# A change to a kernel

A Trainium2 kernel in raw Bass. Each change is traced through the code before it is run; then its result is given, and at the end why.

## The inputs

From the reference program:

~~~python
D_MODEL = 1024
BATCH = 1
SEQ = 256
DEPTH = 2
N_MIXERS = 2
NORM_EPS = 1e-6
GDN_K_HEADS = 8
GDN_V_HEADS = 16
GDN_HEAD_K = 128
GDN_HEAD_V = 128
GDN_CONV = 4
GDN_CHUNK = 64
GDN_QK = GDN_K_HEADS * GDN_HEAD_K
GDN_V = GDN_V_HEADS * GDN_HEAD_V
GDN_CONV_DIM = 2 * GDN_QK + GDN_V
GDN_PROJ = GDN_CONV_DIM + GDN_V + 2 * GDN_V_HEADS
SC_WIDTH = 2 * D_MODEL
SC_CONV = 3
SC_PROJ = 4 * SC_WIDTH
N_GDN_LAYERS = (DEPTH + 1) // 2
N_SC_LAYERS = DEPTH // 2
DEPTH_2 = 1
RET_HEADS = D_MODEL // 256
RET_QK_DIM = D_MODEL
RET_V_DIM = 2 * D_MODEL
RET_HEAD_QK = RET_QK_DIM // RET_HEADS
RET_HEAD_V = RET_V_DIM // RET_HEADS
RET_CHUNK = 128
ROPE_BASE = 10000.0
GN_EPS = 1e-5
CONV_DIM = D_MODEL
CONV_WIDTH = 31
LN_EPS = 1e-5
RMS_EPS = 1e-6
IN_SPLITS = (RET_QK_DIM, RET_QK_DIM, RET_V_DIM, RET_V_DIM, CONV_DIM, CONV_DIM, CONV_DIM, D_MODEL, D_MODEL)
IN_WIDTH = sum(IN_SPLITS)
_drawn_inputs = setup_inputs
def setup_inputs(seed=0):
    out = dict(first_inputs(seed))
    for name, value in second_inputs(seed + 1).items():
        if name != "x":
            out[name + "_2"] = value
    return out
def setup_inputs(seed=0):
    import zlib
    import numpy as np
    out = dict(_drawn_inputs(seed))
    spreads = {}
    factors = {'b_ada_2': 4.65,
     'pre_norm_g_2': 8.0,
     'conv_b_2': 23.637,
     'conv_ln_g_2': 8.0,
     'conv_ln_b_2': 42.948,
     'post_norm_g_2': 8.0}
    for name, (base, spread) in spreads.items():
        noise = np.random.default_rng([zlib.crc32(name.encode()), seed]).standard_normal(out[name].shape)
        drawn = base * np.exp(spread * noise) if base else spread * noise
        out[name] = __import__('jax').numpy.asarray(drawn.astype(out[name].dtype))
    for name, factor in factors.items():
        out[name] = (out[name] * factor).astype(out[name].dtype)
    return out
~~~

## The kernel

This version passes the check below. Parts that the changes do not touch are left out, as marked.

~~~python
import math
from contextlib import ExitStack
import numpy as np
import concourse.bass as bass
from concourse import mybir
F32 = mybir.dt.float32
F32R = mybir.dt.float32r
I32 = mybir.dt.int32
ACT = mybir.ActivationFunctionType
ALU = mybir.AluOpType
AX_X = mybir.AxisListType.X
P = 128
SEQ = 256
NT = SEQ // P
D = 1024
KT = D // P
# ... lines 17 to 25 left out
SCW = 2 * D
# ... lines 27 to 37 left out
GROUPS = [(0, 0), (1, 0), (0, 1), (1, 1), (2, 0), (3, 0), (2, 1), (3, 1)]
STAGE1 = [4, 6, 8, 10]
ROUNDS = STAGE1[-1] + 8
OUT_FROM = ROUNDS - 6
Z_AHEAD = 7
OUT_SPLITS = [(0, 0, 1), (2, 1, 0), (OUT_FROM, 1, 1), (OUT_FROM + 3, 2, 0), (OUT_FROM + 4, 2, 1), (OUT_FROM + 5, 3, 0)]
CC = 256
RING = 4
# ... lines 46 to 52 stand in the diff
OUT_PIECES = 2
HANDED = [name for before, name in zip(ORDER, ORDER[1:]) if READ_BY[name] != READ_BY[before]]
FIRST = {}
COUNT = dict(PHASES)
_g = 0
for _n, _c in PHASES:
    FIRST[_n] = _g
# ... lines 60 to 62 left out
assert COUNT["sc_in"] == 4 * KT
# ... lines 64 to 69 left out
def build(nc, x_in, pre_norm_w, post_norm_w, gdn_w_in, gdn_conv_w, gdn_A_log, gdn_dt_bias, gdn_norm_w, gdn_w_out,
# ... lines 71 to 73 left out
    with ctx:
        def sem(name):
            return ctx.enter_context(nc.semaphore(name))
# ... lines 77 to 91 left out
        K = 1024
# ... lines 93 to 96 left out
        x = new("x", [P, NT, D])
# ... lines 98 to 101 left out
        ada = [at(f"ada{s}", o_ar + (44 + 4 * s) * K, [P, D]) for s in range(ADA)]
        ada_sum = at("ada_sum", o_ar + 32 * K, [P, ADA, D])
# ... lines 104 to 106 left out
        row = at("row", o_row, [P, D])
# ... lines 108 to 121 left out
        ss, ms, part, rstd, yss = new("ss", [P, 4]), new("ms", [P, 4]), new("part", [P, 4]), new("rstd", [P, 4]), new("yss", [P, NT, D // CW2])
# ... lines 123 to 125 left out
        xn = at("xn", o_ar, [P, NT, D])
        hx = at("hx", o_ar + 8 * K, [P, KT, SEQ])
        junk = at("junk", o_ar + 8 * K, [P, NT, D])
# ... lines 129 to 144 left out
        S = [qkvT[:, 0:VH, 0:P], S1[:, :, :]]
# ... lines 146 to 168 left out
        vt = at("vt", o_q + 16 * K, [P, NT, 2 * D])
        o_t = o_q + 32 * K
        st = at("st", o_t, [P, RH, 3 * P])
        glu, rp1, rp2 = (at(n, o_t + 2 * s * K, [P, 2, SEQ]) for s, n in enumerate(("glu", "rp1", "rp2")))
# ... lines 173 to 185 left out
        psum = ctx.enter_context(nc.psum_tensor("psum", [P, 8, 512], F32))
        def bank(b, inner=SEQ):
# ... lines 188 to 190 left out
        half_done = sem("half_done")
        bank_free = sem("bank_free")
        ada_ready = [sem(f"ada_ready{s}") for s in range(ADA)]
        ada_used = sem("ada_used")
        x_loaded = [sem(f"x_loaded{t}") for t in range(NT)]
        vecs_loaded, small_loaded, ba_loaded, rope_loaded = (
            sem(n) for n in ("vecs_loaded", "small_loaded", "ba_loaded", "rope_loaded"))
        row_loaded, decay_loaded, cleared, padded = (
            sem(n) for n in ("row_loaded", "decay_loaded", "cleared", "padded"))
        small_turned, small_ready = sem("small_turned"), sem("small_ready")
        pre_ss, pre_rstd, xn_ready = sem("pre_ss"), sem("pre_rstd"), sem("xn_ready")
        turned, hx_ready, hhi_ready, h_ready = (
            sem(n) for n in ("turned", "hx_ready", "hhi_ready", "h_ready"))
        y_ready, post_rstd = sem("y_ready"), sem("post_rstd")
        x_ready = sem("x_ready")
        out_done = sem("out_done")
        y_squared, first_done = sem("y_squared"), sem("first_done")
        post_std, pre_std, ln_rstd, o_std, gn_std = (
            sem(n) for n in ("post_std", "pre_std", "ln_rstd", "o_std", "gn_std"))
# ... lines 210 to 256 left out
        block = ctx.enter_context(nc.Block())
# ... lines 258 to 280 left out
        def _(sp):
# ... lines 282 to 290 left out
            def phase(name, where, with_ada=False, start=0, of=cols):
                g0 = FIRST[name]
                def step(i):
                    for j in range(4):
# ... lines 295 to 297 left out
                        if with_ada and j < ADA:
                            if not isinstance(i, int):
                                sp.wait_ge(ada_used, i * ADA + (j + 1))
                            sp.dma_start(ada[j][:, :], w_ada_2[0][bass.ds(i * P, P), j * D:(j + 1) * D]).then_inc(ada_ready[j], 16)
# ... lines 302 to 309 left out
            def load_x(t):
                sp.dma_start(x[:, t, :], x_in[0, t * P:(t + 1) * P, :]).then_inc(x_loaded[t], 16)
# ... lines 312 to 392 left out
            sp.dma_start(row[:, :], post_norm_w[0:1, :].to_broadcast([P, D])).then_inc(row_loaded, 16)
            phase("gdn_out", four_pieces(gdn_w_out[0]), start=1, of=wide_cols)
            sp.wait_ge(y_op_ready, KT)
            phase("sc_in", lambda i, j: (sc_w_in[0], 0, i * CC + (0, 2 * SCW, SCW, 3 * SCW)[j]), with_ada=True)
            sp.wait_ge(x_ready, NT * OUT_PIECES)
            sp.dma_start(row[:, :], post_norm_w[1:2, :].to_broadcast([P, D])).then_inc(row_loaded, 16)
            sp.dma_start(decay[:, :, :], decays).then_inc(decay_loaded, 16)
            sp.dma_start(pos_i[:, :], positions_2.to_broadcast([P, SEQ])).then_inc(rope_loaded, 16)
            phase("sc_out", four_pieces(sc_w_out[0]), of=wide_cols)
            win = w_in_2[0]
            o_k, o_v, o_zr, o_uv, o_ug, o_zc, o_g = 0, 2 * D, 4 * D, 6 * D, 7 * D, 8 * D, 9 * D
            phase("glu", lambda i, j: (win, 0, i * 512 + ((o_uv if j % 2 else o_ug) + j // 2 * CC)))
            sp.wait_ge(x_ready, 2 * NT * OUT_PIECES)
            sp.dma_start(row[:, :], post_norm_g_2[0:1, :].to_broadcast([P, D])).then_inc(row_loaded, 16)
            phase("qk", lambda i, j: (win, 0, i * 1024 + (o_k + j * CC)))
            phase("v", two_pieces(win, o_v), of=wide_cols)
            phase("zret", two_pieces(win, o_zr), of=wide_cols)
            phase("zconv", lambda i, j: (win, 0, o_zc + j * CC))
            phase("gates", lambda i, j: (win, 0, i * 1024 + (o_g + j * CC)))
            phase("ret_out", two_halves(w_ret_out_2[0]))
            phase("conv_out", lambda i, j: (w_conv_out_2[0], 0, j * CC))
            phase("w_out", two_pieces(w_out_2[0], 0), of=wide_cols)
            for t in range(NT):
                for q in range(OUT_PIECES):
                    c = slice(q * D // OUT_PIECES, (q + 1) * D // OUT_PIECES)
                    sp.wait_ge(x_ready, (2 * NT + t) * OUT_PIECES + q + 1)
                    sp.dma_start(out[0, t * P:(t + 1) * P, c], x[:, t, c]).then_inc(out_done, 16)
            sp.wait_ge(out_done, 16 * NT * OUT_PIECES)
        VECS, SMALL = 16 * 9, 16 * 5
        @block.tensor
        def _(pe):
# ... lines 424 to 427 left out
            def chunk(i, g0, j, b, a_hi, a_lo, k0, channels, part, operand=None):
                o = bank(b)
                if part is None:
                    pe.wait_ge(bank_free, i * 4 + (g0 + j + 1))
                elif part == 0:
                    pe.wait_ge(bank_free, i * 4 + (g0 + j + 2))
                for h in range(2):
                    s = j % 2 * 2 + h
                    pe.wait_ge(lo_ready, i * 8 + (2 * (g0 + j) + h + 1))
                    for m in range(2):
                        mine = slice(m * P, (m + 1) * P)
                        for k in range(KH2):
# ... lines 440 to 443 left out
                            first = m == 0 and h == 0 and k == 0 and part != 1
                            last = h == 1 and k == KH2 - 1 and part != 0
# ... lines 446 to 449 left out
                    mm.then_inc(half_done, 1)
            def chunk_apart(i, g0, j, operand=None):
                pe.wait_ge(bank_free, i * 4 + (g0 + j + 1))
                for h in range(2):
                    s = j % 2 * 2 + h
                    pe.wait_ge(lo_ready, i * 8 + (2 * (g0 + j) + h + 1))
                    for m in range(2):
                        o, mine = psum[:, 2 * j + m, :], slice(m * P, (m + 1) * P)
# ... lines 458 to 463 left out
                    mm.then_inc(half_done, 1)
            def wide_piece(g, h, m, b, a_hi, a_lo, k, start, stop):
                s, mine = g % 2 * 2 + h, slice(m * P, (m + 1) * P)
# ... lines 467 to 471 left out
            def wide_half(g, h, b, a_hi, a_lo, k, start, stop, operand=None):
# ... lines 473 to 477 left out
                mm.then_inc(half_done, 1)
            def wide_last(g, b, a_hi, a_lo, k, operand=None):
                for m in range(NT):
                    for h in range(2):
# ... lines 482 to 486 left out
                        if m:
                            mm.then_inc(half_done, 1)
                        elif h:
                            mm.then_inc(first_done, 1)
            def wide_phase(name, a_hi, a_lo, operand=None, beside=None, upto=None):
                g0 = FIRST[name]
                for c in range(upto or COUNT[name]):
                    g = g0 + c
                    if c % 2 == 0:
                        pe.wait_ge(bank_free, g + 2)
                    if name == ORDER[-1] and c == COUNT[name] - 1:
# ... lines 498 to 504 left out
            def wide_deep(name, a_hi, a_lo, operand, start=0):
                g0 = FIRST[name]
                for c in range(start, COUNT[name]):
                    if c % 4 == 0:
                        pe.wait_ge(bank_free, g0 + c // 2 + 2)
                    if c == COUNT[name] - 1:
                        wide_last(g0 + c, c // 4 * 2, a_hi, a_lo, c % 4 * KH2)
                        return
                    for h in range(2):
# ... lines 514 to 520 stand in the diff
                def step(i, i_beside=None):
                    for j in range(4):
                        if name == "sc_in":
                            chunk_apart(i, g0, j, operand if j == 0 else None)
                        elif deep:
                            chunk(i, g0, j, j // 2, a_hi, a_lo, j % 2 * KT, channels, j % 2, operand if j == 1 else None)
                        else:
# ... lines 528 to 532 left out
                if beside is not None:
                    for i in range(COUNT[name] // 4):
                        step(i)
                elif loop_beside is not None:
                    n = COUNT[name] // 4
# ... lines 538 to 541 left out
                else:
                    loop(pe, COUNT[name] // 4, step)
# ... lines 544 to 546 left out
            def pre_norm(n, fill=(0, 0)):
                for t in range(NT):
                    keep_clock(fill[t])
                    for k in range(KT):
                        if k % KH2 == 0:
                            pe.wait_ge(xn_ready, (NT * n + t) * 2 + k // KH2 + 1)
                        mm = pe.transpose(bank(4 + k // 2, P)[:, k % 2 * NT + t, :], xn[:, t, k * P:(k + 1) * P], ident)
# ... lines 554 to 580 left out
            def keys_by_queries(p, c):
                n, cs = NT * p + c, slice(c * P, (c + 1) * P)
# ... lines 583 to 624 left out
            def beside_z(c):
# ... lines 626 to 634 left out
                if 1 <= c < 5:
                    pe.wait_ge(qkv_ready, COUNT["qkv"])
# ... lines 637 to 650 left out
            def level5_w(n):
                p, c = GROUPS[n]
                if n == 0:
                    pe.wait_ge(bank_free, 4 + FIRST["z"] + Z_AHEAD - 1)
# ... lines 655 to 696 left out
            def apply(p, stage):
                b0, b1 = (bank(b - 2 * (p % 2), P) for b in (6, 7))
# ... lines 699 to 702 left out
                if stage == 1:
                    pe.wait_ge(s6_ready, GROUPS.index((p, 0)) + 1)
# ... lines 705 to 707 left out
                    if p == 1:
                        pe.wait_ge(bank_free, 4 + FIRST["gdn_out"])
# ... lines 710 to 726 left out
                if stage == 4:
                    pe.wait_ge(s6_ready, GROUPS.index((p, 1)) + 1)
# ... lines 729 to 745 left out
            for r in range(ROUNDS):
                if r < 8:
                    level5_w(r)
                if r < 4:
# ... lines 750 to 752 left out
                    if m:
                        mm.then_inc(half_done, 1)
# ... lines 755 to 766 left out
                if r >= OUT_FROM:
                    c, h = (r - OUT_FROM) // 2, (r - OUT_FROM) % 2
                    wide_half(FIRST["gdn_out"] + c, h, 0, yT_hi, yT_lo, c * KH2, c == 0, False, (y_op_ready, 0))
            wide_deep("gdn_out", yT_hi, yT_lo, (y_op_ready, 0), start=(ROUNDS - OUT_FROM) // 2)
            pe.wait_ge(bank_free, 4 + FIRST["gdn_out"] + 4)
            pre_norm(1, (4, 3))
            keep_clock(1)
            phase("sc_in", hT_hi, hT_lo, True, operand=(h_ready, KT // 2))
            wide_deep("sc_out", yT_hi, yT_lo, (y_op_ready, KT))
            pe.wait_ge(ada_used, ADA * (KT + 1))
            pe.wait_ge(bank_free, 4 + FIRST["sc_out"] + 4)
# ... lines 778 to 793 left out
            phase("glu", hT_hi, hT_lo, True, operand=(h_ready, KT), beside=gate_rows)
            phase("qk", hT_hi, hT_lo, True)
            def scores(c):
                if c == 0:
                    pe.wait_ge(rp_step, 2 * RH)
                if c < RH:
                    b = psum[:, 4 + c, :]
                    for o, keys, queries in ((b[:, 0:SEQ], slice(0, P), slice(0, SEQ)), (b[:, SEQ:SEQ + P], slice(P, SEQ), slice(P, SEQ))):
# ... lines 802 to 805 left out
            def weighted_sums(c):
# ... lines 807 to 810 left out
                vh = slice(h * RDV, (h + 1) * RDV)
# ... lines 812 to 816 left out
            wide_phase("zret", hT_hi, hT_lo, beside=weighted_sums)
# ... lines 818 to 827 left out
            phase("zconv", hT_hi, hT_lo, True, beside=turn_two)
            phase("gates", hT_hi, hT_lo, True)
            def layer_norm(c):
# ... lines 831 to 838 left out
                if c == 2:
# ... lines 840 to 842 left out
                    for n, part in enumerate(rest):
                        mm = pe.matmul(psum[:, 7, 0:SEQ], ones, part, start=(n == 0), stop=(n == len(rest) - 1))
# ... lines 845 to 847 left out
            wide_phase("w_out", hT_hi, hT_lo, operand=(mop_ready, 0))
        @block.scalar
        def _(act):
            def split_hi(g0, i, j, h):
# ... lines 852 to 856 left out
                act.wait_ge(half_done, i * 8 + (2 * (g0 + j) + h + 1))
# ... lines 858 to 861 left out
            def chunks(name, each=None, unroll=False, ahead=0, held=0, upto=None):
                g0 = FIRST[name]
                def step(i):
                    for j in range(4 if upto is None else min(4, upto - 4 * i)):
                        if not unroll or ahead <= 4 * i + j < COUNT[name] - held:
                            split_ahead(g0, i, j)
                        elif held and 4 * i + j == COUNT[name] - 1:
                            split_hi(g0, i, j + 1, 1)
                        if j == 0 and name in HANDED and READ_BY[name] == "act":
                            act.wait_ge(bank_free, 4 + g0)
                        if each is not None:
                            each(i, j, i * 8 + (2 * (g0 + j) + 6))
                if unroll:
                    for i in range(COUNT[name] // 4):
# ... lines 876 to 897 stand in the diff
                        act.wait_ge(turned, KT // 2 * n + kp + 1)
                        for k in range(2):
                            i = act.activation(hT_hi[:, 2 * kp + k, :], bank(4 + kp)[:, k, :], ACT.Copy, scale=gain(2 * kp + k))
                    else:
                        act.wait_ge(hx_ready, kp + 1)
                        i = act.activation(hT_hi[:, 2 * kp:2 * kp + 2, :], hx[:, 2 * kp:2 * kp + 2, :], ACT.Copy)
                    i.then_inc(hhi_ready, 1)
                    if n == 0 and kp == KT // 4 - 1:
                        split_hi(0, 0, 0, 0)
                if n == 0:
# ... lines 908 to 939 stand in the diff
            act.wait_ge(cleared, 1)
            act.activation(warm[:, 2:3], eps_r[:, :], ACT.Sqrt)
            pre_norm(0, lambda k: gain1[:, k:k + 1])
            act.wait_ge(small_ready, 2)
            gr = slice(G_ROW, G_ROW + VH)
            def exponentials(p):
                if p == 0:
                    act.wait_ge(wd_sub, 1)
                    act.activation(eg[:, :, :], bgt[:, :, gr], ACT.Exp)
                    act.activation(rk[:, :, :], lnss[:, :, :], ACT.Exp, scale=-0.5)
# ... lines 950 to 952 left out
                for c in range(NT):
                    act.wait_ge(grow_ready, NT * p + c + 1)
                    for a in range(HG):
                        g = G_ROW + HG * p + a
                        i = act.activation(E[:, c, a, :], bank((4, 6)[c], P)[:, a, :], ACT.Relu, scale=-1.0, bias=bgt[:, c, g:g + 1])
                    i.then_inc(fall_ready, 1)
                for c in range(NT):
                    act.wait_ge(fall_ready, NT * p + c + 1)
                    act.activation(E[:, c, :, :], E[:, c, :, :], ACT.Exp, scale=-1.0).then_inc(e_ready, 1)
            def silu(c):
                act.wait_ge(bank_free, 4 + c + 1)
                act.activation(qkvT[:, 2 * QKV[c]:2 * QKV[c] + 2, :], cacc[c % 2][:, :, :], ACT.Silu).then_inc(qkv_ready, 1)
            def squares(n):
# ... lines 966 to 969 left out
                act.activation(sq[n % 2][:, :, :], qkvT[:, 2 * QKV[n]:2 * QKV[n] + 2, :], ACT.Square).then_inc(sq_ready, 1)
            act.activation(warm[:, 0:1], eps_r[:, :], ACT.Silu)
            for c in range(COUNT["qkv"]):
                split_hi(0, 0, c + 1, 1)
                if c == 6:
                    act.wait_ge(l2_sum, KT // 2)
                    act.activation(lnss[:, :, :].rearrange("p t n -> p (t n)"), psum[:, 7, 0:NT * KH], ACT.Ln, bias=eps_r[:, :]).then_inc(lnss_ready, 1)
# ... lines 977 to 982 left out
                act.wait_ge(half_done, 2 * c + 6)
                if c >= 2:
                    act.wait_ge(qkv_ready, c - 1)
                for m in range(2):
                    w = (GCONV - 1) * 32 + 2 * QKV[c] + m
                    a = act.activation(cacc[c % 2][:, m, :], bank(c % 4)[:, m, :], ACT.Copy, scale=par[:, 0, w:w + 1])
# ... lines 989 to 996 left out
                if c == 3:
# ... lines 998 to 1003 left out
                    act.activation(gl[gr, :], gl[gr, :], ACT.Exp, scale=-1.0).then_inc(gate_a, 1)
                    act.wait_ge(gate_a, 2)
                    act.activation(gs[gr, :], gl[gr, :], ACT.Ln, bias=1.0).then_inc(gate_a, 1)
            squares(4)
            squares(5)
            silu(COUNT["qkv"] - 1)
            def beside_z(i, j, done):
# ... lines 1011 to 1013 left out
                if j % 2:
                    act.wait_ge(half_done, done)
                    act.activation(zo[:, :, c // 2 * CW2:(c // 2 + 1) * CW2], psum[:, j - 1:j + 1, :], ACT.Silu).then_inc(bank_free, 2)
                if 1 <= c < 5:
                    for n in (2 * c - 2, 2 * c - 1):
                        t, q = n // NPAIR, n % NPAIR
                        act.wait_ge(v_turned, n + 1)
                        for a in range(HG):
                            h = HG * q + a
                            v = act.activation(qkvT[:, 2 * KT + h, t * P:(t + 1) * P], bank(5 + n % 2, P)[:, a, :], ACT.Copy, scale=bgt[:, t, h:h + 1])
# ... lines 1024 to 1029 left out
            def level5(n):
                p, c = GROUPS[n]
                hs = slice(HG * p, HG * (p + 1))
                act.wait_ge(t5_done, n + 1)
                act.activation(Tc[BS:2 * BS, c * VH + HG * p:c * VH + HG * (p + 1), 0:BS], bank(1, BS)[BS:2 * BS, 0:HG, :], ACT.Copy)
                for b in (0, 2):
                    rows, right = slice(b * BS, (b + 1) * BS), slice((b + 1) * BS, (b + 2) * BS)
# ... lines 1037 to 1042 left out
            def apply(p, stage):
                b0, b1 = (bank(b - 2 * (p % 2), P) for b in (6, 7))
                if stage == 1:
                    act.wait_ge(u_done, p + 1)
                    act.activation(U[:, :, :], b0, ACT.Copy).then_inc(u_ready, 1)
                if stage == 2:
# ... lines 1049 to 1051 left out
                    act.activation(osq[0][:, :, :], b1, ACT.Square).then_inc(osqa_ready, 1)
                    act.wait_ge(s1_done, p + 1)
                    act.activation(s1[:, :, :], b0, ACT.Copy).then_inc(s1_ready, 1)
# ... lines 1055 to 1062 left out
                if stage == 4:
                    act.wait_ge(vn_done, p + 1)
                    act.activation(V[:, :, :], b0, ACT.Copy).then_inc(vn_ready, 1)
                if stage == 5:
# ... lines 1067 to 1069 left out
                    act.activation(osq[1][:, :, :], qS[p % 2][:, :, :], ACT.Square).then_inc(osqb_ready, 1)
                if stage == 6:
                    hs = slice(HG * p, HG * (p + 1))
                    act.wait_ge(o_var, p + 1)
                    act.activation(o_rs[:, :, hs], o_ss[:, :, hs], ACT.Sqrt).then_inc(o_std, 1)
            def turn_y(q):
                for kp in (2 * q, 2 * q + 1):
                    act.wait_ge(yT_turned, kp + 1)
                    act.activation(yT_hi[:, 2 * kp:2 * kp + 2, :], bank(2 + kp % 2), ACT.Copy, scale=nw_col[:, :]).then_inc(yhi_ready, 1)
            for r in range(ROUNDS):
                if r == 4:
                    act.wait_ge(half_done, 4 + 2 * FIRST["gdn_out"])
                    act.activation(zo[:, :, 3 * CW2:4 * CW2], psum[:, 4:6, :], ACT.Silu).then_inc(bank_free, 2)
# ... lines 1083 to 1099 left out
            def sc_each(i, j, done):
# ... lines 1101 to 1107 left out
                act.wait_ge(half_done, done)
                act.wait_ge(bank_free, i * 4 + (4 + g + j - 1))
                act.activation(sc_part[:, j % 2, :, :], psum[:, 2 * j:2 * j + 2, SEQ:2 * SEQ], ACT.Copy).then_inc(sc_act, 1)
                if j == 3:
                    act.wait_ge(bank_free, i * 4 + (4 + g + 4))
# ... lines 1113 to 1126 left out
            def glu_each(i, j, done):
                if j % 2 == 0:
                    act.wait_ge(half_done, done)
                    act.activation((glu, rp1)[j // 2][:, :, :], bank(j), ACT.Sigmoid).then_inc(glu_ready, 1)
            chunks("glu", glu_each)
            chunks("qk")
            def tokens_out(dst, func):
                def each(i, j, done):
                    if j % 2:
                        act.wait_ge(half_done, done)
                        act.activation(dst[:, :, bass.ds(i * 1024 + j // 2 * CW2, CW2)], psum[:, j - 1:j + 1, :], func).then_inc(bank_free, 2)
                return each
            def channels_out(dst, func):
                def each(i, j, done):
                    act.wait_ge(half_done, done)
                    act.activation(dst[:, bass.ds(i * 8 + 2 * j, 2), :], bank(j), func).then_inc(bank_free, 1)
# ... lines 1143 to 1145 left out
            def group_norm(h):
# ... lines 1147 to 1149 left out
                act.activation(grs[:, :], gmv[:, :, 1], ACT.Sqrt, bias=eps_n[:, :]).then_inc(gn_std, 1)
                act.wait_ge(gn_rec, 2 * (h + 1))
                for t in range(NT):
# ... lines 1153 to 1155 left out
                    act.activation(og[t][:, :], psum[:, 4 + n % 4, :], ACT.Identity, scale=grs[:, t:t + 1], bias=gnm[:, t:t + 1]).then_inc(gn_ready, 1)
# ... lines 1157 to 1174 left out
            chunks("zconv", turned_pairs, unroll=True)
            gates = channels_out(gab, ACT.Sigmoid)
            chunks("gates", gates, unroll=True)
            def layer_norm(i, j, done):
                c = 4 * i + j
                if c == 1:
                    for q in range(KT // 2):
                        pair = slice(2 * q, 2 * q + 2)
                        act.wait_ge(xc_ready, q + 1)
                        act.activation(a2[:, pair, :], cv[:, pair, :], ACT.Square).then_inc(a2_ready, 1)
                if c == 3:
                    act.wait_ge(var_done, 1)
                    act.activation(lnm[:, 1, :], psum[:, 7, 0:SEQ], ACT.Sqrt, scale=1.0 / D, bias=eps_n[:, :]).then_inc(ln_step, 1)
                if c == 4:
                    for n in range(KT):
                        act.wait_ge(lns_ready, n // 2 + 1)
                        act.activation(cv[:, n, :], cv[:, n, :], ACT.Silu, scale=par[:, 1, V_LG + n:V_LG + n + 1],
                                       bias=par[:, 1, V_LB + n:V_LB + n + 1]).then_inc(lna_ready, 1)
                if c == 5:
                    for q in range(KT // 2):
                        pair = slice(2 * q, 2 * q + 2)
# ... lines 1196 to 1198 left out
            act.activation(warm[:, 1:2], eps_r[:, :], ACT.Sqrt)
# ... lines 1200 to 1203 left out
            chunks("w_out", y_norm(2, "w_out"))
        @block.gpsimd
        def _(pool):
# ... lines 1207 to 1220 left out
            pool.wait_ge(qkv_ready, COUNT["qkv"])
# ... lines 1222 to 1224 left out
            pool.wait_ge(lo_ready, 2 * (FIRST["z"] + 7))
# ... lines 1226 to 1228 left out
            for p in range(NPAIR):
                if p == 0:
                    pool.wait_ge(half_done, 4 + 2 * FIRST["gdn_out"])
# ... lines 1232 to 1239 left out
            for n in range(NT * RH):
                h, t = n // NT, n % NT
                pool.wait_ge(gn_ready, n + 1)
                vh = slice(h * RDV, (h + 1) * RDV)
# ... lines 1244 to 1255 left out
        @block.vector
        def _(dve):
# ... lines 1258 to 1265 left out
            def chunks(name, each=None, unroll=False, before_last=None, ahead=0, held=0, upto=None):
                g0 = FIRST[name]
                def step(i):
                    for j in range(4 if upto is None else min(4, upto - 4 * i)):
                        if not unroll or ahead <= 4 * i + j:
                            split_lo(g0, i, j + 1, 1)
                            if not held or 4 * i + j < COUNT[name] - 1:
                                split_lo(g0, i, j + 2, 0)
                        if j == 0 and name in HANDED and READ_BY[name] == "dve":
                            dve.wait_ge(bank_free, 4 + g0)
                        if each is not None:
                            each(i, j, i * 8 + (2 * (g0 + j) + 6))
                if unroll:
                    for i in range(COUNT[name] // 4):
                        step(i)
                elif before_last is not None:
                    loop(dve, COUNT[name] // 4 - 1, step)
                    before_last()
# ... lines 1284 to 1302 stand in the diff
                    dve.wait_ge(turned, KT // 2 * n + kp + 1)
                    for k in (2 * kp, 2 * kp + 1):
                        i = dve.tensor_scalar(hx[:, k, :], bank(4 + kp)[:, k % 2, :], gain(k), shift(k), ALU.mult, ALU.add)
                    i.then_inc(hx_ready, 1)
                for kp in range(KT // 2):
                    if shift is not None and kp % 2 == 0:
                        shifted(kp)
                        shifted(kp + 1)
                    dve.wait_ge(hhi_ready, KT // 2 * n + kp + 1)
                    if shift is not None:
                        pair = slice(2 * kp, 2 * kp + 2)
                        i = part_lo(hT_lo[:, pair, :], hx[:, pair, :], hT_hi[:, pair, :])
                    else:
                        for k in (2 * kp, 2 * kp + 1):
                            i = dve.scalar_tensor_tensor(out=hT_lo[:, k, :], in0=bank(4 + kp)[:, k % 2, :], scalar=gain(k),
                                                         in1=hT_hi[:, k, :].bitcast(F32), op0=ALU.mult, op1=ALU.subtract)
                    i.then_inc(h_ready, 1)
                    if n == 0 and kp == KT // 4 - 1:
                        split_lo(0, 0, 0, 0)
# ... lines 1322 to 1332 stand in the diff
                                             op0=ALU.mult, op1=ALU.add).then_inc(x_ready, 1)
            def y_norm(n, name, between=None):
                mid, last = COUNT[name] // 2 - 1, COUNT[name] - 1
                b0, g0 = FIRST_BANK.get(name, 0), FIRST[name]
# ... lines 1337 to 1361 stand in the diff
                return par[:, 1, v + k:v + k + 1]
            dve.memset(eps_r[:, :], RMS_EPS)
            dve.memset(eps_n[:, :], NORM_EPS)
            dve.memset(bg[:, :], 0.0).then_inc(cleared, 1)
            dve.memset(gain2[:, 0:1], 0.0).then_inc(bank_free, 4)
            dve.memset(gain2[:, 1:2], 0.0).then_inc(half_done, 4)
            dve.wait_ge(small_turned, 1)
# ... lines 1369 to 1377 left out
            gr = slice(G_ROW, G_ROW + VH)
            def taps(c):
                dve.wait_ge(tap0, c + 1)
                n = 0
                for tap in range(GCONV - 2, -1, -1):
                    s = GCONV - 1 - tap
                    for m in range(2):
# ... lines 1385 to 1393 left out
                        else:
                            a.then_inc(bank_free, 1)
            def products(p):
                for c in range(NT):
# ... lines 1398 to 1401 left out
                    for s, o, done in ((1, LT, lt_ready), (0, PT, pt_ready)):
                        for e in range(2):
                            two = slice(HG * p + 2 * e, HG * p + 2 * e + 2)
# ... lines 1405 to 1407 left out
            for c in range(COUNT["qkv"]):
# ... lines 1409 to 1431 left out
                if c == 4:
# ... lines 1433 to 1437 left out
                    for t in range(NT):
                        cs = slice(t * P, (t + 1) * P)
# ... lines 1440 to 1513 left out
            def apply(p, stage):
                b0, b1 = (bank(b - 2 * (p % 2), P) for b in (6, 7))
# ... lines 1516 to 1573 left out
            def sc_whole(o, i, j, done):
                dve.wait_ge(half_done, done)
                dve.wait_ge(sc_act, i * 6 + (1, 2, 4, 5)[j])
                dve.tensor_tensor(o[:, :, :], psum[:, 2 * j:2 * j + 2, 0:SEQ], sc_part[:, j % 2, :, :], ALU.add).then_inc(bank_free, 1)
            def sc_each(i, j, done):
# ... lines 1579 to 1582 left out
                if j == 1:
                    ada_rows(i, 1)
                    sc_whole(sc_cb, i, 1, done)
                    dve.wait_ge(bank_free, i * 4 + (4 + g + 2))
                    dve.tensor_tensor(sc_cu[:, :, :], sc_cb[:, :, :], sc_u[:, :, :], ALU.mult).then_inc(sc_cu_ready, 1)
                if j == 2:
# ... lines 1589 to 1601 left out
                    dve.wait_ge(bank_free, i * 4 + (4 + g + 3))
# ... lines 1603 to 1654 left out
            gates = slice(2 * KT, 3 * KT)
            dve.wait_ge(mod_done, 2)
            dve.tensor_tensor(mod[:, gates], psum[:, 2, gates], par[:, 1, V_BADA + 2 * KT:V_BADA + 3 * KT], ALU.add).then_inc(mod_ready, 1)
# ... lines 1658 to 1660 left out
            def conv_op(pair, tap, e):
# ... lines 1662 to 1664 left out
                if tap == 0 and e == 0:
                    dve.wait_ge(bank_free, 4 + FIRST["glu"] + 2 * pair + 2)
# ... lines 1667 to 1675 left out
            def glu_each(i, j, done):
                c = 4 * i + j
                if j % 2:
                    dve.wait_ge(half_done, done)
                    dve.wait_ge(glu_ready, i * 2 + (j // 2 + 1))
                    dve.tensor_tensor(aP[:, bass.ds(i * 4 + j // 2 * 2, 2), CPAD:CPAD + SEQ], bank(j), (glu, rp1)[j // 2][:, :, :],
                                      ALU.mult).then_inc(bank_free, 2)
# ... lines 1683 to 1689 left out
                if c == 6:
                    dve.wait_ge(gate_row, 1)
                    dve.wait_ge(row_loaded, 16 * 3)
                    for s in range(2):
                        half = slice(512 * s, 512 * (s + 1))
                        dve.tensor_tensor(row[:, half], row[:, half], psum[:, 4 + s, :], ALU.mult).then_inc(row_mul, 1)
# ... lines 1696 to 1698 left out
            def rotate(i, j, done):
                c = 4 * i + j
                conv_share(3)
                dve.wait_ge(half_done, done)
                dve.tensor_tensor(rp1[:, :, :], bank(j), cos2, ALU.mult)
                dve.tensor_tensor(rp2[:, :, :], bank(j), sin2, ALU.mult).then_inc(bank_free, 1)
                dve.wait_ge(bank_free, 4 + FIRST["qk"] + c + 1)
# ... lines 1706 to 1708 left out
            dve.wait_ge(bank_free, 4 + FIRST["qk"])
# ... lines 1710 to 1717 left out
            dve.wait_ge(bank_free, 4 + FIRST["v"])
# ... lines 1719 to 1754 left out
            def layer_norm(i, j, done):
# ... lines 1756 to 1758 left out
                if c == 1:
                    dve.wait_ge(mean_done, 1)
                    dve.tensor_scalar(lnm[:, 0, :], psum[:, 6, 0:SEQ], 1.0 / D, None, ALU.mult).then_inc(ln_mean, 1)
# ... lines 1762 to 1775 left out
                if j % 2:
                    dve.wait_ge(half_done, done)
                    b = 2 * i + j // 2
                    o = gab[:, 2 * b:2 * b + 2, :]
                    dve.tensor_tensor(o, bank(j // 2), o, ALU.mult).then_inc(bank_free, 2)
# ... lines 1781 to 1785 left out
            def merged(i, j, done):
# ... lines 1787 to 1789 left out
                dve.wait_ge(half_done, done)
                dve.tensor_tensor(rp2[:, :, :], bank((FIRST_BANK["conv_out"] + j) % 4), gab[:, KT + 2 * j:KT + 2 * j + 2, :], ALU.mult).then_inc(bank_free, 1)
                dve.wait_ge(bank_free, 4 + FIRST["conv_out"] + j + 1)
# ... lines 1793 to 1845 left out
~~~

## The check

Each version is built for the chip and then run in the instruction-level simulator with its race detector on. The run must end, and the outputs must be finite and agree with the reference within bounds. A version can fail by a data race, a semaphore race, a deadlock, NaN or inf, wrong values, a read of memory that it has not written, or a refusal by the build. The simulator fills memory that was never written with NaN and refuses most reads of bytes that still belong to an earlier tile.

## Change 1, to the kernel above

~~~diff
--- before.py
+++ after.py
@@ -46,7 +46,7 @@
 PHASES = [("qkv", 16), ("z", 8), ("gdn_out", 8), ("sc_in", 32), ("sc_out", 8), ("glu", 8), ("qk", 8), ("v", 8),
           ("zret", 8), ("zconv", 4), ("gates", 8), ("ret_out", 8), ("conv_out", 4), ("w_out", 4)]
 ORDER = [name for name, _ in PHASES]
-READ_BY = {name: "act" if name in ("z", "gdn_out", "sc_out", "v", "zret", "zconv", "gates", "w_out") else "dve" for name in ORDER}
+READ_BY = {name: "act" if name in ("z", "v", "zret", "zconv", "gates") else "dve" for name in ORDER}
 DEEP = ("gdn_out", "sc_out", "ret_out")
 CW2 = 2 * CC
 FIRST_BANK = {"conv_out": 2, "w_out": 2}
@@ -514,7 +514,7 @@
                         wide_half(g0 + c, h, c // 4 * 2, a_hi, a_lo, c % 4 * KH2, c % 4 == 0, c % 4 == 3, operand if c < 4 else None)
             def phase(name, a_hi, a_lo, channels, deep=False, operand=None, beside=None, loop_beside=None):
                 g0 = FIRST[name]
-                if name in HANDED and ORDER[ORDER.index(name) - 1] in DEEP:
+                if name in ("sc_in", "glu"):
                     pe.wait_ge(bank_free, 4 + g0)
                 if deep:
                     pe.wait_ge(*operand)
@@ -876,22 +876,23 @@
                         step(i)
                 else:
                     loop(act, COUNT[name] // 4, step)
-            def x_squares(n, t):
-                for q in range(2):
-                    c = slice(q * CW2, (q + 1) * CW2)
-                    if n == 0:
-                        act.wait_ge(x_loaded[t], 16)
-                    else:
-                        act.wait_ge(x_ready, (NT * (n - 1) + t) * OUT_PIECES + q + 1)
-                    act.activation(junk[:, t, c], x[:, t, c], ACT.Square, scale=D ** -0.5, accum_out=ss[:, 2 * t + q:2 * t + q + 1]).then_inc(pre_ss, 1)
+            def x_square(n, t, q):
+                c = slice(q * CW2, (q + 1) * CW2)
+                if n == 0:
+                    act.wait_ge(x_loaded[t], 16)
+                else:
+                    act.wait_ge(x_ready, (NT * (n - 1) + t) * OUT_PIECES + q + 1)
+                act.activation(junk[:, t, c], x[:, t, c], ACT.Square, scale=D ** -0.5, accum_out=ss[:, 2 * t + q:2 * t + q + 1]).then_inc(pre_ss, 1)
+            def x_root(n, t):
                 act.wait_ge(pre_ss, (NT * n + t) * 2 + 2)
                 act.wait_ge(pre_rstd, (NT * n + t) * 2 + 1)
                 act.activation(ms[:, t:t + 1], ss[:, 2 * t + 1:2 * t + 2], ACT.Sqrt, bias=part[:, t:t + 1]).then_inc(pre_std, 1)
             def pre_norm(n, gain=None):
                 if n == 0:
                     for t in range(NT):
-                        x_squares(n, t)
-                if n == 0:
+                        for q in range(2):
+                            x_square(n, t, q)
+                        x_root(n, t)
                     act.wait_ge(small_ready, 1)
                 for kp in range(KT // 2):
                     if n < 2:
@@ -908,32 +909,38 @@
                     split_hi(0, 0, 0, 1)
                     split_hi(0, 0, 1, 0)
             def y_square(n, b, block, t):
-                act.wait_ge(y_ready, 4 * n + 2 * block + t + 1)
                 return act.activation(junk[:, t, block * CW2:(block + 1) * CW2], psum[:, b + t, :], ACT.Square, scale=D ** -0.5,
                                       accum_out=yss[:, t, block:block + 1])
             def y_root(t):
-                act.activation(ms[:, 2 + t:3 + t], yss[:, t, 1:2], ACT.Sqrt, bias=part[:, 2 + t:3 + t]).then_inc(post_std, 1)
+                return act.activation(ms[:, 2 + t:3 + t], yss[:, t, 1:2], ACT.Sqrt, bias=part[:, 2 + t:3 + t]).then_inc(post_std, 1)
             def y_norm(n, name):
                 mid, last = COUNT[name] // 2 - 1, COUNT[name] - 1
                 b0 = FIRST_BANK.get(name, 0)
                 def each(i, j, done):
                     c = 4 * i + j
                     if c == mid:
-                        y_square(n, b0, 0, 0)
-                        y_square(n, b0, 0, 1).then_inc(bank_free, COUNT[name] // 2)
+                        act.wait_ge(half_done, done)
+                        for t in range(NT):
+                            y_square(n, b0, 0, t).then_inc(y_squared, 1)
                     if c == last:
                         b = (b0 + 2) % 4
+                        act.wait_ge(first_done, n + 1)
                         y_square(n, b, 1, 0).then_inc(y_squared, 1)
-                        act.wait_ge(y_squared, n + 1)
+                        act.wait_ge(y_squared, 4 * n + NT + 1)
                         act.wait_ge(post_rstd, 3 * n + 1)
                         y_root(0)
                         if n < 2:
-                            x_squares(n + 1, 0)
-                        y_square(n, b, 1, 1).then_inc(bank_free, COUNT[name] // 2)
-                        act.wait_ge(bank_free, 4 + FIRST[name] + COUNT[name])
+                            x_square(n + 1, 0, 0)
+                        act.wait_ge(half_done, done)
+                        y_square(n, b, 1, 1).then_inc(y_squared, 1)
+                        act.wait_ge(y_squared, 4 * n + NT + 2)
                         y_root(1)
                         if n < 2:
-                            x_squares(n + 1, 1)
+                            x_square(n + 1, 0, 1)
+                            x_root(n + 1, 0)
+                            for q in range(2):
+                                x_square(n + 1, 1, q)
+                            x_root(n + 1, 1)
                 return each
             def col(v):
                 return lambda k: par[:, 1, v + k:v + k + 1]
@@ -1284,19 +1291,22 @@
                     step(COUNT[name] // 4 - 1)
                 else:
                     loop(dve, COUNT[name] // 4, step)
-            def normed(n, t):
-                steps = (NT * n + t) * 2
-                dve.wait_ge(pre_ss, steps + 1)
+            def x_part(n, t):
+                dve.wait_ge(pre_ss, (NT * n + t) * 2 + 1)
                 dve.tensor_scalar(part[:, t:t + 1], ss[:, 2 * t:2 * t + 1], RMS_EPS, None, ALU.add).then_inc(pre_rstd, 1)
+            def x_rstd(n, t):
                 dve.wait_ge(pre_std, NT * n + t + 1)
                 dve.reciprocal(rstd[:, t:t + 1], ms[:, t:t + 1]).then_inc(pre_rstd, 1)
-                dve.wait_ge(pre_rstd, steps + 2)
+            def normed(n, t):
+                dve.wait_ge(pre_rstd, (NT * n + t) * 2 + 2)
                 for q in range(2):
                     c = slice(q * CW2, (q + 1) * CW2)
                     dve.tensor_scalar(xn[:, t, c], x[:, t, c], rstd[:, t:t + 1], None, ALU.mult).then_inc(xn_ready, 1)
             def pre_norm(n, gain, shift=None, between=None):
                 if n == 0:
                     for t in range(NT):
+                        x_part(n, t)
+                        x_rstd(n, t)
                         normed(n, t)
                     between()
                 def shifted(kp):
@@ -1322,11 +1332,13 @@
             def y_piece(n, b, block, t):
                 columns = slice(block * CW2, (block + 1) * CW2)
                 dve.wait_ge(row_loaded, 16 * (n + 1))
-                dve.tensor_tensor(xn[:, t, columns], psum[:, b + t, :], row[:, columns], ALU.mult).then_inc(y_ready, 1)
-            def x_next(n, t):
+                dve.wait_ge(y_squared, 4 * n + NT * block + t + 1)
+                return dve.tensor_tensor(xn[:, t, columns], psum[:, b + t, :], row[:, columns], ALU.mult)
+            def x_next(n, t, scaled):
                 dve.wait_ge(post_std, NT * n + t + 1)
                 dve.reciprocal(rstd[:, 2 + t:3 + t], ms[:, 2 + t:3 + t]).then_inc(post_rstd, 1)
                 dve.wait_ge(post_rstd, 3 * n + t + 2)
+                dve.wait_ge(*scaled)
                 for q in range(OUT_PIECES):
                     c = slice(q * D // OUT_PIECES, (q + 1) * D // OUT_PIECES)
                     dve.scalar_tensor_tensor(out=x[:, t, c], in0=xn[:, t, c], scalar=rstd[:, 2 + t:3 + t], in1=x[:, t, c],
@@ -1337,25 +1349,26 @@
                 def each(i, j, done):
                     c = 4 * i + j
                     if c == mid:
-                        dve.wait_ge(half_done, done)
-                        for t in range(NT):
-                            y_piece(n, b0, 0, t)
+                        y_piece(n, b0, 0, 0).then_inc(y_ready, 1)
+                        y_piece(n, b0, 0, 1).then_inc(bank_free, COUNT[name] // 2)
                     if c == mid + 1:
-                        dve.wait_ge(bank_free, 4 + g0 + COUNT[name] // 2)
                         dve.tensor_scalar(part[:, 2:2 + NT], yss[:, :, 0], RMS_EPS, None, ALU.add).then_inc(post_rstd, 1)
                     if c == last:
                         b = (b0 + 2) % 4
-                        dve.wait_ge(first_done, n + 1)
-                        y_piece(n, b, 1, 0)
-                        x_next(n, 0)
-                        dve.wait_ge(half_done, done)
-                        y_piece(n, b, 1, 1)
+                        y_piece(n, b, 1, 0).then_inc(y_ready, 1)
+                        x_next(n, 0, (y_ready, 2 * n + 2))
+                        y_piece(n, b, 1, 1).then_inc(bank_free, COUNT[name] // 2)
                         if n < 2:
+                            x_part(n + 1, 0)
+                        x_next(n, 1, (bank_free, 4 + g0 + COUNT[name]))
+                        if n < 2:
+                            x_rstd(n + 1, 0)
+                            x_part(n + 1, 1)
                             normed(n + 1, 0)
-                        x_next(n, 1)
                         if between is not None:
                             between()
                         if n < 2:
+                            x_rstd(n + 1, 1)
                             normed(n + 1, 1)
                 return each
             def col(v, k):
~~~

### Trace

1. The hunks in order.
 - READ_BY: gdn_out, sc_out and w_out move from "act" to "dve", so HANDED changes.
 - PE `phase`: the HANDED/DEEP test becomes `name in ("sc_in", "glu")`.
 - ACT `x_squares` is split into `x_square` and `x_root` (junk, ss, ms; pre_ss, pre_std).
 - ACT `y_square`, `y_root`, `y_norm`: the squares read PSUM on half_done/first_done and count y_squared; bank_free increments are gone.
 - DVE `normed` is split into `x_part`, `x_rstd`, `normed` (part, rstd, xn).
 - DVE `y_piece` waits on y_squared; `x_next` gains a wait pair.
 - DVE `y_norm`: bank_free increments arrive here, and the tail is reordered.

2. HANDED. FIRST is z 16, gdn_out 24, sc_in 32, sc_out 64, glu 72, v 88, ret_out 116, conv_out 124, w_out 128. Before the change HANDED was z, sc_in, sc_out, glu, v, ret_out, w_out. Afterwards it is z, gdn_out, v, ret_out. The old PE test selected names whose predecessor is deep: sc_in (after gdn_out) and glu (after sc_out). The literal pair is the same set, so PE still waits for 36 and 76.

3. Can two engines increment bank_free unordered? ACT's last z increment is `zo ... then_inc(bank_free, 2)` at r == 4, reaching 28. DVE's first gdn_out increment is in `y_piece(n, b0, 0, 1).then_inc(bank_free, 4)`. DVE `chunks` now executes `dve.wait_ge(bank_free, 28)` at j == 0, and `y_piece` also waits for y_squared, which ACT increments after the zo activation. From 28 to 76 only DVE appears as incrementer, so the dropped handovers at sc_in, sc_out and glu join one engine to itself. ACT's v phase still waits for 92, ret_out on DVE still waits for 120, and w_out follows conv_out on DVE. The printed order is complete.

4. Does the new DVE wait for 28 deadlock? It needs the PE's last z chunk (rounds r < 4) and ACT at r == 4. The call site on DVE is left out. The callback handles c == mid, whose half_done value 60 needs PE beyond the rounds, so the printed lines give no cycle.

5. Middle block, n = 0, c = 3. ACT waits half_done 2*(24+3)+6 = 60, squares bank 0 (y_squared 1), then bank 1 (y_squared 2). DVE waits 1 and multiplies bank 0 (y_ready 1), then waits 2 and multiplies bank 1 (bank_free 32). Do ACT and DVE touch one bank together? The Trainium skill on PSUM says that even two reads of one bank and quadrant by different engines collide. ACT is at bank 1 while DVE is at bank 0, and DVE enters bank 1 only after y_squared 2. No overlap. PE reuse behind bank_free 32 is behind both readers, since DVE's queue is strict FIFO and had waited for ACT.

6. `part[:, 2:4]` at c = 4 lost its bank_free wait. It reads yss[:, :, 0] for both t. DVE already passed y_squared >= 4n+2 at mid, and both accumulations precede that. ACT's next write of yss[:, :, 0] comes after its wait on post_rstd 3n+1. This holds.

7. Last block, n = 0, by hand.
 - ACT: first_done 1, square bank 2 (y_squared 3), wait 3 = 4n+NT+1, wait post_rstd 1, y_root(0) makes post_std 1.
 - DVE: y_piece waits 3, y_ready 2. x_next(0,0) waits post_std 1, post_rstd 2, then y_ready 2, and makes x_ready 1, 2.
 - ACT: x_square(1,0,0) waits x_ready 1, pre_ss 5. Then half_done 68, square bank 3, y_squared 4, y_root(1), post_std 2.
 - DVE: y_piece(1,1) waits 4, bank_free 36. x_part(1,0) waits pre_ss 5, makes pre_rstd 5. x_next(0,1) waits post_std 2, post_rstd 3, bank_free 36, and makes x_ready 3, 4.
 - ACT: x_square(1,0,1) pre_ss 6; x_root(1,0) waits pre_ss 6 and pre_rstd 5, pre_std 3. x_square(1,1,0) and (1,1,1) wait x_ready 3, 4, pre_ss 7, 8.
 - DVE: x_rstd(1,0) waits pre_std 3, pre_rstd 6. x_part(1,1) waits pre_ss 7, pre_rstd 7. normed(1,0) waits 6.
 - ACT: x_root(1,1) waits pre_ss 8 and pre_rstd 7, pre_std 4. DVE: x_rstd(1,1) pre_rstd 8, normed(1,1) waits 8.
 Each wait has an increment issued without needing anything behind it. No cycle.

8. Same-engine read-after-write on xn. The Trainium skill on the Vector engine warns that the DRAIN after every op does not make this safe. x_next(n,0) reads both halves of xn[:, 0]: each is written by a piece that increments y_ready, two per n, so 2n+2 needs both. x_next(n,1) reads xn[:, 1], whose pieces increment bank_free; 4+g0+COUNT needs both (28+4+4 = 36). For w_out the steps are 2 and 2, from 132 to 136, matching 4+128+4.

9. normed(n+1,0) reads x[:, 0] and overwrites xn[:, 0], with no direct x_ready wait. The chain is x_ready, ACT x_square on both halves, pre_ss, x_root, pre_std, x_rstd. x_next(n,0) is complete by then. rstd[:, t] is covered by the pre_rstd wait. For t = 1 the chain is the same.

10. Startup, n = 0. ACT runs x_square twice then x_root per t; DVE runs x_part, x_rstd, normed per t. pre_rstd goes 1, 2, 3, 4, and ACT waits for 1 and 3. No cycle.

11. junk is written earlier now. It aliases hx at `o_ar + 8 * K`; other tenants of those bytes are left out. At mid of gdn_out and sc_out, chunks 0 to 3 cover all 16 k tiles of the operand, so half_done implies that operand is finished; at mid of w_out, chunk 1 likewise completes the first block. hx in pre_norm(2) is written after `turned`, behind xn_ready and pre_std, hence after all x_square writes. Its reads precede h_ready, which PE waited on for glu. Repeated ACT writes of a junk slice are separated by its y_squared and pre_ss waits.

12. Other readers. row is reloaded after x_ready 4 and 8, behind every y_piece of that n. ACT's sc_each first waits for bank_free 35, met when DVE moves it from 32 to 36. PE's `bank_free, 4 + FIRST["sc_out"] + 4` is 72, made by DVE at mid. `between` keeps its place after x_next(n,1) and before normed(n+1,1), and normed(n+1,0) is still ahead of it, so PE's inputs come in compatible order.

13. Last c, PE against readers. `wide_last` increments first_done after m = 0 and half_done only in m = 1. ACT reads bank 2 while PE writes bank 3, and reads bank 3 after half_done. DVE follows ACT by y_squared. For w_out b = (2+2)%4 = 0, used alike on both engines.

14. Weighing. No fault was found. The riskiest new access is DVE reading a bank that ACT has just squared, with DVE also freeing it; `dve.wait_ge(y_squared, 4 * n + NT * block + t + 1)` closes it. What remains open is the unseen tenants of junk and the unseen DVE call site of gdn_out. The forecast is a pass.

Verdict before the run: it passes the check (chance of passing: 87 in 100).

### Result

The version passed the check. It also gave the right result on a Trainium2 chip.

## Why change 1 passed

A near version failed with a data race:

~~~text
PsumBankConflict: PSUM bank conflict (core 0): DVE READ(psum) and the earlier Activation READ(psum) both use PSUM bank 2, partitions 0-31, and nothing orders them: the earlier instruction is Activation instruction #309 and engine DVE is only synchronized with Activation instructions through #308.
Prior Instruction I-6282 : ACT Activation wait:S[first_done]>=1 out=[dt.float32@junk_104_set+512:[[2048, 128], [1, 512]], dt.float32@yss_94_set+1:[[4, 128], [1, 1]]] in=[dt.float32@psum_set+1024:[[4096, 128], [1, 512]], 0, 0.03125, 0] func=ActivationFunctionType.Square  update:S[y_squared]++1
[cut]
~~~

From that version to this one (the hunks that bear on the fault; 2 others are left out):

~~~diff
--- before.py
+++ after.py
@@ -47,5 +47,5 @@
           ("zret", 8), ("zconv", 4), ("gates", 8), ("ret_out", 8), ("conv_out", 4), ("w_out", 4)]
 ORDER = [name for name, _ in PHASES]
-READ_BY = {name: "act" if name in ("z", "gdn_out", "sc_out", "v", "zret", "zconv", "gates", "w_out") else "dve" for name in ORDER}
+READ_BY = {name: "act" if name in ("z", "v", "zret", "zconv", "gates") else "dve" for name in ORDER}
 DEEP = ("gdn_out", "sc_out", "ret_out")
 CW2 = 2 * CC
@@ -920,21 +920,20 @@
                     c = 4 * i + j
                     if c == mid:
-                        act.wait_ge(y_ready, 4 * n + NT)
-                        y_square(n, b0, 0, 0)
-                        y_square(n, b0, 0, 1).then_inc(bank_free, COUNT[name] // 2)
+                        act.wait_ge(half_done, done)
+                        for t in range(NT):
+                            y_square(n, b0, 0, t).then_inc(y_squared, 1)
                     if c == last:
                         b = (b0 + 2) % 4
                         act.wait_ge(first_done, n + 1)
                         y_square(n, b, 1, 0).then_inc(y_squared, 1)
-                        act.wait_ge(y_squared, NT * n + 1)
+                        act.wait_ge(y_squared, 4 * n + NT + 1)
                         act.wait_ge(post_rstd, 3 * n + 1)
-                        y_root(0).then_inc(post_std, 1)
+                        y_root(0)
                         if n < 2:
                             x_square(n + 1, 0, 0)
                         act.wait_ge(half_done, done)
                         y_square(n, b, 1, 1).then_inc(y_squared, 1)
-                        act.wait_ge(y_squared, NT * n + 2)
-                        act.wait_ge(y_ready, 4 * n + 2 * NT)
-                        y_root(1).then_inc(bank_free, COUNT[name] // 2)
+                        act.wait_ge(y_squared, 4 * n + NT + 2)
+                        y_root(1)
                         if n < 2:
                             x_square(n + 1, 0, 1)
@@ -1334,9 +1333,11 @@
                 columns = slice(block * CW2, (block + 1) * CW2)
                 dve.wait_ge(row_loaded, 16 * (n + 1))
-                return dve.tensor_tensor(xn[:, t, columns], psum[:, b + t, :], row[:, columns], ALU.mult).then_inc(y_ready, 1)
-            def x_next(n, t, rooted):
-                dve.wait_ge(*rooted)
+                dve.wait_ge(y_squared, 4 * n + NT * block + t + 1)
+                return dve.tensor_tensor(xn[:, t, columns], psum[:, b + t, :], row[:, columns], ALU.mult)
+            def x_next(n, t, scaled):
+                dve.wait_ge(post_std, NT * n + t + 1)
                 dve.reciprocal(rstd[:, 2 + t:3 + t], ms[:, 2 + t:3 + t]).then_inc(post_rstd, 1)
                 dve.wait_ge(post_rstd, 3 * n + t + 2)
+                dve.wait_ge(*scaled)
                 for q in range(OUT_PIECES):
                     c = slice(q * D // OUT_PIECES, (q + 1) * D // OUT_PIECES)
@@ -1349,17 +1350,13 @@
                     c = 4 * i + j
                     if c == mid:
-                        dve.wait_ge(half_done, done)
-                        for t in range(NT):
-                            y_piece(n, b0, 0, t)
+                        y_piece(n, b0, 0, 0).then_inc(y_ready, 1)
+                        y_piece(n, b0, 0, 1).then_inc(bank_free, COUNT[name] // 2)
                     if c == mid + 1:
-                        dve.wait_ge(bank_free, 4 + g0 + COUNT[name] // 2)
                         dve.tensor_scalar(part[:, 2:2 + NT], yss[:, :, 0], RMS_EPS, None, ALU.add).then_inc(post_rstd, 1)
                     if c == last:
                         b = (b0 + 2) % 4
-                        dve.wait_ge(first_done, n + 1)
-                        y_piece(n, b, 1, 0)
-                        x_next(n, 0, (post_std, n + 1))
-                        dve.wait_ge(half_done, done)
-                        y_piece(n, b, 1, 1)
+                        y_piece(n, b, 1, 0).then_inc(y_ready, 1)
+                        x_next(n, 0, (y_ready, 2 * n + 2))
+                        y_piece(n, b, 1, 1).then_inc(bank_free, COUNT[name] // 2)
                         if n < 2:
                             x_part(n + 1, 0)
~~~

The easiest place to break is the last block of `y_norm`, where ACT squares a PSUM bank and DVE multiplies the same bank. The Trainium skill on PSUM says two engines must not access one bank and quadrant together, reads against reads included.

In the near version both engines started from the same event. ACT had `act.wait_ge(first_done, n + 1)` before `y_square(n, b, 1, 0)`, and DVE had `dve.wait_ge(first_done, n + 1)` before `y_piece(n, b, 1, 0)`. The message names ACT #309, the bank 2 square with `wait:S[first_done]>=1`, while DVE is synchronized only through #308. By the code, bank 3 had the same gap behind `half_done` (no message names it).

This version puts `dve.wait_ge(y_squared, 4 * n + NT * block + t + 1)` inside `y_piece`. For n = 0 it waits for 3 before bank 2 and 4 before bank 3, each raised by the square of that bank. The kernel before the change used the opposite order: `y_square` waited on `y_ready`.

DVE now reads last, so it also frees the banks. The `READ_BY` edit makes DVE wait for `bank_free` 28 at gdn_out, after ACT's z increments.

The trace in hindsight. Steps 5 and 7 decided it: y_squared 1 and 2 order banks 0 and 1, then 3 and 4 order banks 2 and 3, and the whole n = 0 tail has no cycle. Step 3 recounts as well: ACT ends z at 28, and DVE alone carries `bank_free` to 76.

Steps 4, 11 and 12 rested partly on left-out lines: the DVE call site of gdn_out, the other tenants of junk's bytes together with the value of `KH2`, and the start of `sc_each`. The pass settles the call site and the tenants for the simulator; the correct chip run is evidence for that run.

To carry over. When a change reorders two engines' reads of one PSUM bank, check that the second reader's wait covers the first reader's own instruction, because a shared wait on the matmul orders neither. Then check that the new last reader is the one that frees the bank, and that its increments follow the previous incrementer's.
